# A change to a kernel

A Trainium2 kernel in Tile. Each change is traced through the code before it is run; then its result is given, and at the end why.

## The inputs

From the reference program:

~~~python
D_MODEL = 1024
BATCH = 1
SEQ = 1024
DEPTH = 2
N_A_LAYERS = DEPTH // 2
N_B_LAYERS = DEPTH - N_A_LAYERS
GDN_HEADS = 8
GDN_DK = 128
GDN_DV = 128
GDN_KDIM = GDN_HEADS * GDN_DK
GDN_VDIM = GDN_HEADS * GDN_DV
QKV_DIM = 2 * GDN_KDIM + GDN_VDIM
GDN_PROJ_DIM = QKV_DIM + GDN_VDIM + 2 * GDN_HEADS
CONV_WIDTH = 4
CHUNK = 64
SB_HEADS = 8
SB_DH = D_MODEL // SB_HEADS
SB_DIM = SB_HEADS * SB_DH
Q_BLOCK = 128
D_FF = -(-8 * D_MODEL // (3 * 256)) * 256
EPS = 1e-6
kernel_name = "yoco_gated_deltanet_stick_breaking"
_drawn_inputs = setup_inputs
def setup_inputs(seed: int = 0) -> dict:
    key = jax.random.key(seed)
    ks = jax.random.split(key, 17)
    f32 = jnp.float32
    def dense(k, shape, fan_in, scale=1.0):
        return jax.random.normal(k, shape, f32) * (scale * fan_in ** -0.5)
    def gain(k, shape):
        return 1.0 + 0.02 * jax.random.normal(k, shape, f32)
    out_scale = (2 * DEPTH) ** -0.5
    x = jax.random.normal(ks[0], (BATCH, SEQ, D_MODEL), f32)
    attn_norm = gain(ks[1], (DEPTH, D_MODEL))
    ffn_norm = gain(ks[2], (DEPTH, D_MODEL))
    gdn_w_in = dense(ks[3], (N_A_LAYERS, D_MODEL, GDN_PROJ_DIM), D_MODEL)
    gdn_conv_w = jax.random.normal(ks[4], (N_A_LAYERS, CONV_WIDTH, QKV_DIM), f32) * CONV_WIDTH ** -0.5
    gdn_a_log = jnp.log(jax.random.uniform(ks[5], (N_A_LAYERS, GDN_HEADS), f32, 1.0, 16.0))
    dt = jnp.exp(jax.random.uniform(ks[6], (N_A_LAYERS, GDN_HEADS), f32,
                                    math.log(1e-3), math.log(1e-1)))
    gdn_dt_bias = dt + jnp.log(-jnp.expm1(-dt))
    gdn_o_gain = gain(ks[7], (N_A_LAYERS, GDN_DV))
    gdn_w_out = dense(ks[8], (N_A_LAYERS, GDN_VDIM, D_MODEL), GDN_VDIM, out_scale)
    kv_norm = gain(ks[9], (D_MODEL,))
    w_kv = dense(ks[10], (D_MODEL, 2 * SB_DIM), D_MODEL)
    k_gain = gain(ks[11], (SB_DH,))
    sb_w_q = dense(ks[12], (N_B_LAYERS, D_MODEL, SB_DIM), D_MODEL)
    sb_q_gain = gain(ks[13], (N_B_LAYERS, SB_DH))
    sb_w_out = dense(ks[14], (N_B_LAYERS, SB_DIM, D_MODEL), SB_DIM, out_scale)
    ffn_w_gu = dense(ks[15], (DEPTH, D_MODEL, 2 * D_FF), D_MODEL)
    ffn_w_down = dense(ks[16], (DEPTH, D_FF, D_MODEL), D_FF, out_scale)
    return {"x": x, "attn_norm": attn_norm, "ffn_norm": ffn_norm,
            "gdn_w_in": gdn_w_in, "gdn_conv_w": gdn_conv_w, "gdn_a_log": gdn_a_log,
            "gdn_dt_bias": gdn_dt_bias, "gdn_o_gain": gdn_o_gain, "gdn_w_out": gdn_w_out,
            "kv_norm": kv_norm, "w_kv": w_kv, "k_gain": k_gain,
            "sb_w_q": sb_w_q, "sb_q_gain": sb_q_gain, "sb_w_out": sb_w_out,
            "ffn_w_gu": ffn_w_gu, "ffn_w_down": ffn_w_down}
def setup_inputs(seed=0):
    import zlib
    import numpy as np
    out = dict(_drawn_inputs(seed))
    spreads = {}
    factors = {'attn_norm': 5.203,
     'ffn_norm': 4.965,
     'gdn_o_gain': 8.0,
     'kv_norm': 23.269,
     'k_gain': 22.451,
     'sb_q_gain': 22.782}
    for name, (base, spread) in spreads.items():
        noise = np.random.default_rng([zlib.crc32(name.encode()), seed]).standard_normal(out[name].shape)
        drawn = base * np.exp(spread * noise) if base else spread * noise
        out[name] = __import__('jax').numpy.asarray(drawn.astype(out[name].dtype))
    for name, factor in factors.items():
        out[name] = (out[name] * factor).astype(out[name].dtype)
    return out
~~~

## The kernel

This version passes the check below. Parts that the changes do not touch are left out, as marked.

~~~python
from contextlib import ExitStack
import concourse.bass as bass
import concourse.tile as tile
from concourse import mybir
from concourse.masks import make_identity
from concourse._compat import with_exitstack
F32 = mybir.dt.float32
F32R = mybir.dt.float32r
U8 = mybir.dt.uint8
AF = mybir.ActivationFunctionType
ALU = mybir.AluOpType
AX = mybir.AxisListType
PSUM = bass.MemoryType.PSUM
DRAM = bass.MemoryType.DRAM
P = 128
# ... lines 16 to 38 left out
):
    nc = tc.nc
    act, dve, pool, pe, sp = nc.scalar, nc.vector, nc.gpsimd, nc.tensor, nc.sync
    x2, out2 = x[0], out[0]
    S, D = x2.shape
    NT = S // P
    KT = D // P
    H = gdn_a_log.shape[1]
    CW = gdn_conv_w.shape[1]
    NU = gdn_conv_w.shape[2] // P
    FF = ffn_w_down.shape[1]
    NF = FF // P
    HB = S // 2
    NTH = NT // 2
    DK = P
    def pool_(name, bufs=1, space=None):
# ... lines 55 to 57 left out
    main = pool_("main")
    pu = pool_("pu", 3, PSUM)
    pi = pool_("pi", 5, PSUM)
    dpool = pool_("dpool", 1, DRAM)
    def u_tile():
        return pu.tile([P, HB], F32, tag="u", name="ups")
    def i_tile(shape=(P, 4, P)):
        return pi.tile(list(shape), F32, tag="i", name="ips")
    def n_tile(shape=(P, S)):
        return main.tile(list(shape), F32, tag="n", name="n", bufs=4)
    def x_tile(dt=F32R):
        return main.tile([P, HB], dt, tag="x", name="x", bufs=4 * KT)
# ... lines 70 to 79 left out
    def split(raw, tag, bufs, shape=None, where=None):
        shape = list(raw.shape) if shape is None else shape
        where = main if where is None else where
        hi = where.tile(shape, F32R, tag=tag, name=tag + "h", bufs=bufs)
        lo = where.tile(shape, F32R, tag=tag, name=tag + "l", bufs=bufs)
        act.copy(hi, raw)
        dve.tensor_tensor(lo, raw, hi, op=ALU.subtract)
        return hi, lo
    def raw_tile(shape):
        return main.tile(shape, F32, tag="raw", name="raw", bufs=3)
    def col_raw(w2, c0):
        raw = raw_tile([P, KT, P])
        sp.dma_start(raw, w2[:, c0 : c0 + P].rearrange("(kt p) c -> p kt c", p=P))
        return raw
    def col_unit(w2, c0, gain=None):
        raw = col_raw(w2, c0)
# ... lines 96 to 100 left out
    def row_unit(w2, r, tag, bufs, where):
        raw = raw_tile([P, D])
        sp.dma_start(raw, w2[r * P : (r + 1) * P, :])
        return split(raw, tag, bufs, where=where)
    def proj_steps(xT, w, take, m=P):
        for hf in range(2):
            yield from proj_half(xT, w, take, hf, m)
    def proj_half(xT, w, take, hf, m=P):
        wh, wl = w
        o = u_tile()[:m]
        for kt in range(KT):
# ... lines 112 to 124 left out
    class Lookahead:
        def __init__(self, units, load, ahead=2):
            self.todo, self.load, self.ready = list(units), load, []
            self.fill(ahead)
# ... lines 129 to 131 left out
        def get(self):
            w = self.ready.pop(0)
            self.fill(1)
            return w
    def run(gen):
        for _ in gen:
            pass
# ... lines 139 to 157 left out
    class Norm:
        def __init__(self, gain, odd_act=True):
            self.gain, self.odd_act, self.xT, self.hn, self.todo = gain, odd_act, [], [], []
        def tile(self, ht):
            n = n_tile()
            ss = main.tile([P, 1], F32, tag="nss", name="nss", bufs=4)
            act.activation(n, ht, AF.Square, scale=float(D) ** -0.5, accum_out=ss)
            (pool if self.odd_act else dve).tensor_scalar(ss, ss, EPS, None, op0=ALU.add)
            power = pool.tensor_tensor(ss, ss, mhalf[:, 0:1], op=ALU.pow)
            if self.odd_act and len(self.hn) % 2:
                act.activation(n, ht, AF.Copy, scale=ss)
            else:
                self.behind = (power, dve.tensor_scalar(n, ht, ss, None, op0=ALU.mult))
            self.hn.append(n)
        def half(self, n=KT):
            if not self.todo:
                self.xT.append([])
                self.todo, self.hn = [(self.hn, kt) for kt in range(KT)], []
            for hn, kt in self.todo[:n]:
                ps = i_tile()
                for j in range(NTH):
                    pe.transpose(ps[:, j, :], hn[j][:, kt * P : (kt + 1) * P], ident)
                xh, xl = x_tile(), x_tile()
                psf = ps.rearrange("p a b -> p (a b)")
                if self.gain is None:
                    act.copy(xh, psf)
                    dve.tensor_tensor(xl, psf, xh, op=ALU.subtract)
                else:
                    g = self.gain[:, kt : kt + 1]
                    act.activation(xh, psf, AF.Copy, scale=g)
                    dve.scalar_tensor_tensor(xl, psf, g, xh, op0=ALU.mult, op1=ALU.subtract)
                self.xT[-1].append((xh, xl))
            self.todo = self.todo[n:]
# ... lines 191 to 196 left out
    def down_steps(hid, w, put):
        n = len(hid)
        for t in range(NT):
            hf, c = divmod(t, NTH)
            sl = slice(c * P, (c + 1) * P)
            for nh in range(2):
                ns = slice(nh * HB, (nh + 1) * HB)
                ps = u_tile()
                for i in range(n):
                    ah, al = hid[i][hf]
# ... lines 207 to 209 left out
                    pe.matmul(ps, al[:, sl], wh[:, ns], start=False, stop=i == n - 1)
                put(t, nh, ps)
                yield 642 * n
    def out_load(oT, hd, n=S):
        raw = raw_tile([P, S])
        sp.dma_start(raw[:, :n], oT[hd][:, :n])
        return raw
    def out_hid(oT, heads, raws=None, last=None):
        hid = [[] for _ in heads]
        if raws is None:
            raws = [out_load(oT, hd, S if last is None or hd != heads[-1] else HB) for hd in heads]
        for hf in range(2):
            for parts, raw in zip(hid, raws):
                src = raw[:, hf * HB : (hf + 1) * HB]
                if last is not None and hf == 1 and parts is hid[-1]:
                    src = last
                ah, al = x_tile(), x_tile()
                act.copy(ah, src)
                (dve, pool)[hf].tensor_tensor(al, src, ah, op=ALU.subtract)
                parts.append((ah, al))
        return hid
    def out_rows(w2, heads, hp=None):
        return [row_unit(w2, hd, "w", 4, main) if hp is None else row_unit(w2, hd, "W", NW, hp) for hd in heads]
    def with_next(steps, fn, *args):
        out = []
        def gen():
            for i, cost in enumerate(steps):
                yield cost
                if i == NT - 1:
                    out.append(fn(*args))
        return out, gen()
    def add_into(acc):
        fresh = not acc
        def put(t, nh, ps):
            if fresh:
                if nh == 0:
                    acc.append([])
                acc[t].append(x_tile(F32))
                act.copy(acc[t][nh], ps)
            else:
                dve.tensor_tensor(acc[t][nh], acc[t][nh], ps, op=ALU.add)
        return put
    def add_rows(acc, src):
        def put(t, nh, ps):
            add(t, nh, ps)
            if nh == 0:
                rows[0] = n_tile()
                sp.dma_start(rows[0][:, :D], src[t * P : (t + 1) * P, :])
            pool.tensor_tensor(acc[t][nh], acc[t][nh], rows[0][:, nh * HB : (nh + 1) * HB], op=ALU.add)
        add, rows = add_into(acc), [None]
        return put
    def final_put(acc, h, done):
        def put(t, nh, ps):
            hs = h[t][:, nh * HB : (nh + 1) * HB]
# ... lines 264 to 270 stand in the diff
            self.hp, self.t = hp, {}
        def __getitem__(self, t):
            if t not in self.t:
                self.t[t] = self.hp.tile([P, D], F32, tag="W", name="h", bufs=NW)
            return self.t[t]
    def keep_rows(norm, dst):
        def done(t, nh, ht):
            if nh == 1:
# ... lines 279 to 284 stand in the diff
            self.hp = hp
            self.X = {n: [None] * 4 for n in ("11", "21", "T1", "T2", "T3", "T4", "22")}
            self.raw, self.nhalf = {}, 0
        def x2(self, dt=F32R):
            return self.hp.tile([P, HB], dt, tag="x2", name="x2", bufs=NX2)
        def columns(self, hn, kt):
            ps = i_tile()
            for j in range(NTH):
                pe.transpose(ps[:, j, :], hn[j][:, kt * P : (kt + 1) * P], ident)
# ... lines 294 to 311 stand in the diff
                if not self.todo:
# ... lines 313 to 342 stand in the diff
            it = self.items(i)
            key, start = {1: ("B", True), 6: ("B", False), 7: ("B", False), 4: ("B", False),
                          2: ("A", True), 5: ("C", True), 3: ("C", False)}[p]
            if start:
                self.bank[i, key] = i_tile((P, HB)) if key == "B" else u_tile()
            ps = self.bank[i, key]
            it.products(p, ps, start, p in (2, 3, 4))
            if p == 2 and not out:
# ... lines 351 to 413 stand in the diff
                for j in range(4):
                    triple(ps, (wh[:, j], wl[:, j]), x[j], start and j == 0, stop and j == 3)
            def e1(self, ps):
                self.t1 = ev()
                act.copy(self.t1, ps)
            def c11(self, ps):
                self.sg = n_tile()
                s = self.sg[:, 0:HB]
                dve.tensor_tensor(s, self.t1, ps, op=ALU.add)
                act.activation(s, s, AF.Silu)
            def u2(self, ps):
                self.t2 = ev()
                act.copy(self.t2, ps)
            def p5(self, ps):
                pass
            def u3(self, ps, c):
                self.t3 = ev()
                act.copy(self.t3, ps)
                dve.tensor_tensor(self.t3, self.t3, c, op=ALU.add)
# ... lines 433 to 583 stand in the diff
            if after is None:
# ... lines 585 to 642 stand in the diff
        HALVES = {"et": 3, "kd": 3, "tmp": 3, "sz": 3, "tm": 1, "ot": 1}
        def half(tag):
            return gp.tile([P, 4, P], F32, tag=tag, name=tag, bufs=HALVES.get(tag, 2))
        def y_tile():
            return gp.tile([P, S], F32, tag="y", name="y", bufs=7)
        xs = [y_tile() for _ in range(NT)]
        def load_x(t):
            sp.dma_start(xs[t], x2[t * P : (t + 1) * P, :])
        load_x(0)
        NR1 = CW * NU
        vec1, vec2 = (half("gb")[:, 0, :] for _ in range(2))
        sp.dma_start(vec1[0:NR1], gdn_conv_w[0].rearrange("w (u p) -> (w u) p", p=P))
        rows2 = []
        for src in (attn_norm, ffn_norm, kv_norm, gdn_o_gain, k_gain, sb_q_gain):
            ap = src if len(src.shape) == 1 else src.rearrange("a b -> (a b)")
            rows2.append(ap.rearrange("(r p) -> r p", p=P))
        offs, r0 = [], 0
        for i, ap in enumerate(rows2):
            if i % 2 == 0:
                load_x(1 + i // 2)
            sp.dma_start(vec2[r0 : r0 + ap.shape[0]], ap)
            offs.append(r0)
            r0 += ap.shape[0]
        NR2 = r0
        wab = half("sz").rearrange("p a (b c) -> p (a b) c", c=64)
        dve.memset(wab, 0.0)
        wi = gdn_w_in[0]
        c_ab = 4 * H * P
        for k, c in ((0, 0), (1, 32)):
            sp.dma_start(wab[:, :, c : c + H],
                         wi[:, c_ab + k * H : c_ab + (k + 1) * H].rearrange("(kt p) c -> p kt c", p=P))
        al8 = gp.tile([64, 2], F32, name="al8")
        sp.dma_start(al8[32 : 32 + H, 0:1], gdn_a_log[0].unsqueeze(1))
        sp.dma_start(al8[32 : 32 + H, 1:2], gdn_dt_bias[0].unsqueeze(1))
        first = {"q": 0, "k": H, "v": 2 * H, "z": 3 * H}
        units = [(hd, n) for hd in range(H) for n in "kvqz"]
        raw0 = col_raw(wi, first["k"] * P)
        for t in range(NTH, NT):
            load_x(t)
        vps = i_tile((P, 2, P))
        pe.transpose(vps[:, 0, :NR1], vec1[0:NR1], ident[:NR1, :NR1])
        pe.transpose(vps[:, 1, :NR2], vec2[0:NR2], ident[:NR2, :NR2])
        convc = cpool.tile([P, NR1], F32, name="convc")
        gains = cpool.tile([P, NR2], F32, name="gains")
        def gain_cols(i, j, n):
            return gains[:, offs[i] + j * n : offs[i] + (j + 1) * n]
        g_attn = [gain_cols(0, j, KT) for j in range(2)]
# ... lines 690 to 692 left out
        norm = Norm(g_attn[0], False)
        xT = norm.xT
        for t in range(NTH):
            norm.tile(xs[t])
# ... lines 697 to 708 left out
        for t in range(NTH, NT):
            norm.tile(xs[t])
# ... lines 711 to 721 left out
        BB = 16
# ... lines 723 to 740 left out
        rows = y_tile()[:64]
# ... lines 742 to 768 left out
        def small(tag, bufs=4):
# ... lines 770 to 791 left out
        def prep_k_steps(hd, hf):
# ... lines 793 to 831 left out
            for b in range(NB):
                src = adv[b * BB : (b + 1) * BB, :].rearrange("s x -> (s x)")
# ... lines 834 to 868 left out
        def scan_steps(hd, hf):
# ... lines 870 to 882 left out
            pairs = [(slice(b, b + 32), slice(b + 32, b + 64)) for b in (0, 64)]
# ... lines 884 to 953 left out
        pend, last_og = [], [None]
# ... lines 955 to 981 left out
        act.activation(sp2, sp2, AF.Exp, scale=-1.0)
# ... lines 983 to 985 left out
        dve.tensor_tensor_scan(rows[A8], cmask[A8], sp1[A8], 0.0, op0=ALU.mult, op1=ALU.add)
# ... lines 987 to 1007 left out
        items = [(hd, hf) for hd in range(H) for hf in range(2)]
# ... lines 1009 to 1017 left out
        def filler():
# ... lines 1019 to 1023 left out
            hid = out_hid(oT0, groups[0], raws)
# ... lines 1025 to 1045 left out
    def mixer_tail(groups, oT, w2, acc, hp, done, before=(), last=None):
# ... lines 1047 to 1055 left out
    with tc.tile_pool(name="ffn0", bufs=1) as hp:
        norm = PairNorm(g_ffn[0], hp)
# ... lines 1058 to 1063 left out
        xT = norm1.xT
    oT1 = dpool.tile([H, P, S], F32, name="oT1")
    with tc.tile_pool(name="sba", bufs=1) as ap_:
# ... lines 1067 to 1143 left out
            def rows(hf):
                hs = slice(hf * HB, (hf + 1) * HB)
                tf = transpose_half(f, hf).rearrange("p a b -> p (a b)")
                act.copy(hi[:, hs], tf)
                dve.tensor_tensor(lo[:, hs], tf, hi[:, hs], op=ALU.subtract)
                return 436
# ... lines 1150 to 1238 left out
        order = list(sb_order())
# ... lines 1240 to 1242 left out
        src = {"q": (sb_w_q[0], 0, g_attn[1]), "k": (w_kv, 0, g_kv), "v": (w_kv, H, g_kv)}
        units = [(hd, n) for hd in range(H) for n in "kqv"]
# ... lines 1245 to 1289 left out
    with tc.tile_pool(name="ffn1", bufs=1) as hp:
        norm = PairNorm(g_ffn[1], hp)
# ... lines 1292 to 1297 left out
_OUTS = [((1, 1024, 1024), 'float32')]
def kernel(**inputs):
# ... lines 1300 to 1306 left out
    for name in _INS:
        a = _np.ascontiguousarray(inputs[name])
        arrays[f"in_{name}_dram"] = a
        args.append(nc.dram_tensor(f"in_{name}_dram", a.shape, _mybir.dt.from_np(a.dtype), kind="ExternalInput").ap())
    for i, (shape, dtype) in enumerate(_OUTS):
        dt = _mybir.dt.from_np(_np.dtype(dtype))
        args.append(nc.dram_tensor(f"out_{i}_dram", shape, dt, kind="ExternalOutput").ap())
# ... lines 1314 to 1316 left out
    got = tuple(r.results[0][f"out_{i}_dram"] for i in range(len(_OUTS)))
    return got[0]
~~~

## The check

Each version is built for the chip and then run in the instruction-level simulator with its race detector on. The run must end, and the outputs must be finite and agree with the reference within bounds. A version can fail by a data race, a semaphore race, a deadlock, NaN or inf, wrong values, a read of memory that it has not written, or a refusal by the build. The simulator fills memory that was never written with NaN and refuses most reads of bytes that still belong to an earlier tile. Tile gives a tile its slot at its first write; tiles of one tag take their slots in the order in which the code first writes them, while other ready work may be reordered; a deadlock over slots is found when the kernel is built.

## Change 1, to the kernel above

~~~diff
--- before.py
+++ after.py
@@ -264,7 +264,7 @@
             dve.tensor_tensor(hs, hs if acc is None else acc[t][nh], ps, op=ALU.add)
             done(t, nh, h[t])
         return put
-    NW = 8
+    NW = 10
     NX2 = 24
     class Rows:
         def __init__(self, hp):
@@ -279,6 +279,10 @@
                 sp.dma_start(dst[t * P : (t + 1) * P, :], ht)
             norm.row(t, nh, ht)
         return done
+    def parts_of(src, hi, lo):
+        act.copy(hi, src)
+        dve.tensor_tensor(lo, src, hi, op=ALU.subtract)
+        return hi, lo
     class PairNorm(Norm):
         def __init__(self, gain, hp):
             super().__init__(gain)
@@ -294,18 +298,15 @@
             return ps.rearrange("p a b -> p (a b)")
         def parts(self, name, j, src, tile_=None):
             tile_ = x_tile if tile_ is None else tile_
-            hi, lo = tile_(), tile_()
-            act.copy(hi, src)
-            dve.tensor_tensor(lo, src, hi, op=ALU.subtract)
-            self.X[name][j] = (hi, lo)
+            self.X[name][j] = parts_of(src, tile_(), tile_())
         def half(self, n=KT):
+            g = lambda kt: self.gain[:, kt : kt + 1]
             if self.nhalf == 0:
                 if not self.todo:
                     self.todo, self.hn = [(self.hn, kt) for kt in range(KT)], []
                 for hn, kt in self.todo[:n]:
-                    ps = self.columns(hn, kt)
                     r = self.x2(F32)
-                    act.activation(r, ps, AF.Copy, scale=self.gain[:, kt : kt + 1])
+                    act.activation(r, self.columns(hn, kt), AF.Copy, scale=g(kt))
                     self.raw[kt] = r
                     self.parts(("11", "21")[kt // 4], kt % 4, r, self.x2)
                 self.todo = self.todo[n:]
@@ -313,30 +314,31 @@
                     self.nhalf = 1
                 return
             hn, self.hn = self.hn, []
-            rr, tt = [], []
+            rr = [self.hp.tile([P, 2, HB], F32, tag="W", name="r2", bufs=NW) for _ in range(4)]
+            tt = []
             for j in range(4):
-                r = self.hp.tile([P, 2, HB], F32, tag="W", name="r2", bufs=NW)
-                act.activation(r[:, 0], self.columns(hn, j), AF.Copy, scale=self.gain[:, j : j + 1])
-                act.activation(r[:, 1], self.columns(hn, 4 + j), AF.Copy, scale=self.gain[:, 4 + j : 5 + j])
+                r = rr[j]
+                act.activation(r[:, 0], self.columns(hn, j), AF.Copy, scale=g(j))
                 t1, t2 = x_tile(F32), x_tile(F32)
-                dve.tensor_tensor(t1, r[:, 0], self.raw[j], op=ALU.subtract)
+                pool.tensor_tensor(t1, r[:, 0], self.raw[j], op=ALU.subtract)
+                act.activation(r[:, 1], self.columns(hn, 4 + j), AF.Copy, scale=g(4 + j))
                 dve.tensor_tensor(t2, r[:, 1], t1, op=ALU.subtract)
-                self.parts("T2", j, t2)
-                rr.append(r)
                 tt.append((t1, t2))
             for j in range(4):
-                self.parts("T1", j, tt[j][0])
+                self.parts("T2", j, tt[j][1])
             for j in range(4):
                 pool.tensor_tensor(rr[j][:, 0], rr[j][:, 1], rr[j][:, 0], op=ALU.subtract)
-                self.parts("T3", j, rr[j][:, 0])
+                self.parts("T1", j, tt[j][0])
             for j in range(4):
                 t2 = tt[j][1]
                 pool.tensor_tensor(t2, self.raw[4 + j], t2, op=ALU.subtract)
-                self.parts("T4", j, t2, self.x2 if j % 2 else x_tile)
+                self.parts("T3", j, rr[j][:, 0])
             for j in range(4):
                 self.parts("22", j, rr[j][:, 1], self.x2 if j % 2 else x_tile)
-    class Wino:
-        ORDER = (1, 2, -4, 6, -3, 5, 7)
+            for j in range(4):
+                self.parts("T4", j, tt[j][1], self.x2 if j % 2 else x_tile)
+    class Seven:
+        ORDER = (1, -3, -4, 6, 2, 5, 7)
         def __init__(self, items):
             self.items, self.bank = items, {}
         def step(self, i, p, out=True):
@@ -351,63 +353,55 @@
                 return
             {1: it.e1, 2: it.c11, 6: it.u2, 5: it.p5, 7: lambda q: it.u3(q, self.bank[i, "C"]),
              4: it.c21, 3: it.c12}[p](ps)
-        def order(self, n, first=()):
-            seq = list(first)
-            for i in range(2 if first else 0, n):
-                for p in self.ORDER:
-                    if p > 0:
-                        seq.append((i, p))
-                    elif i > 0:
-                        seq.append((i - 1, -p))
-            return seq + [(n - 1, 3), (n - 1, 4)]
     def triple(ps, a, b, start, stop):
         (ah, al), (bh, bl) = a, b
         pe.matmul(ps, ah, bh, start=start, stop=False, skip_group_check=True)
         pe.matmul(ps, ah, bl, start=False, stop=False, skip_group_check=True)
         pe.matmul(ps, al, bh, start=False, stop=stop, skip_group_check=True)
-    def ffn(norm, rows, w_gu, w_down, hp, done, after=None):
+    def ffn(norm, rows, w_gu, w_down, hp, done, after=None, sizes=(1, 2, 2, 2, 2, 2)):
         X = norm.X
         NPAIR = NF // 2
-        def w4(dt=F32R, where=None):
-            if where is None:
-                return hp.tile([P, 2, 4, P], dt, tag="W", name="w", bufs=NW)
-            return where.tile([P, 2, 4, P], dt, tag="w", name="w", bufs=4)
+        def W(dt=F32):
+            return hp.tile([P, 2, 4, P], dt, tag="W", name="w", bufs=NW)
+        def mw(dt=F32R):
+            return main.tile([P, 2, 4, P], dt, tag="w", name="w", bufs=4)
         def ev():
-            return hp.tile([P, HB], F32, tag="ev", name="ev", bufs=5)
-        def parts(src, dst):
-            hi, lo = dst(), dst()
-            act.copy(hi, src)
-            dve.tensor_tensor(lo, src, hi, op=ALU.subtract)
-            return hi, lo
+            return hp.tile([P, HB], F32, tag="ev", name="ev", bufs=4)
         hid = {}
-        hsum = [dpool.tile([4, P, 7, P], F32, name="hsum") for _ in range(NPAIR)]
+        hsa = [dpool.tile([4, P, 8, P], F32, name="hsa") for _ in range(NPAIR)]
+        hsb = [dpool.tile([4, P, 3, P], F32, name="hsb") for _ in range(NPAIR)]
         class Unit:
             XN = {1: "11", 2: "21", 3: "22", 4: "T4", 5: "T1", 6: "T2", 7: "T3"}
             def __init__(self, i):
                 self.i, self.w, self.sg = i, {}, None
-            def load(self):
-                self.g = col_raw(w_gu, self.i * P)
-                self.u = col_raw(w_gu, FF + self.i * P)
-            def prep(self):
-                g = self.g.rearrange("p (a b) c -> p a b c", a=2)
-                u = self.u.rearrange("p (a b) c -> p a b c", a=2)
-                hi, lo = parts(g, lambda: w4(F32R, main))
-                self.w[1], self.w[2] = (hi[:, 0], lo[:, 0]), (hi[:, 1], lo[:, 1])
-                yield
-                s = w4(F32)
-                pool.tensor_tensor(s[:, 0], u[:, 0], u[:, 1], op=ALU.add)
-                pool.tensor_tensor(s[:, 1], s[:, 0], g[:, 0], op=ALU.subtract)
-                hi, lo = parts(s, w4)
-                self.w[5], self.w[6] = (hi[:, 0], lo[:, 0]), (hi[:, 1], lo[:, 1])
-                yield
-                r = w4(F32)
-                pool.tensor_tensor(r[:, 0], g[:, 0], u[:, 0], op=ALU.subtract)
-                pool.tensor_tensor(r[:, 1], g[:, 1], s[:, 1], op=ALU.subtract)
-                hi, lo = parts(r, w4)
-                self.w[7], self.w[3] = (hi[:, 0], lo[:, 0]), (hi[:, 1], lo[:, 1])
-                yield
-                self.w[4] = parts(u[:, 1], lambda: hp.tile([P, 4, P], F32R, tag="a22", name="a22", bufs=2))
-                yield
+            def load_u(self):
+                self.u = col_raw(w_gu, FF + self.i * P).rearrange("p (a b) c -> p a b c", a=2)
+            def load_g(self):
+                self.g = col_raw(w_gu, self.i * P).rearrange("p (a b) c -> p a b c", a=2)
+            def sum12(self):
+                self.s = W()
+                pool.tensor_tensor(self.s[:, 0], self.u[:, 0], self.u[:, 1], op=ALU.add)
+                pool.tensor_tensor(self.s[:, 1], self.s[:, 0], self.g[:, 0], op=ALU.subtract)
+            def sum34(self):
+                self.r = W()
+                pool.tensor_tensor(self.r[:, 0], self.g[:, 0], self.u[:, 0], op=ALU.subtract)
+                pool.tensor_tensor(self.r[:, 1], self.g[:, 1], self.s[:, 1], op=ALU.subtract)
+            def both(self, a, b, src, tile_):
+                hi, lo = parts_of(src, tile_(F32R), tile_(F32R))
+                self.w[a], self.w[b] = (hi[:, 0], lo[:, 0]), (hi[:, 1], lo[:, 1])
+            def one(self, a, src):
+                t = W(F32R)
+                self.w[a] = parts_of(src, t[:, 0], t[:, 1])
+            def split12(self):
+                self.both(5, 6, self.s, W)
+            def split_g(self):
+                self.both(1, 2, self.g, mw)
+            def split3(self):
+                self.one(7, self.r[:, 0])
+            def split4(self):
+                self.one(3, self.r[:, 1])
+            def split22(self):
+                self.one(4, self.u[:, 1])
             def products(self, p, ps, start, stop):
                 wh, wl = self.w[p]
                 x = X[self.XN[p]]
@@ -433,151 +427,182 @@
             def c21(self, ps):
                 s = self.sg[:, 0:HB]
                 dve.tensor_tensor(s, s, ps, op=ALU.mult)
+                hid[self.i] = self.sg[:, :S].rearrange("p (c b x) -> p c b x", b=2, x=P)
             def c12(self, ps):
                 s = self.sg[:, HB:S]
                 dve.tensor_tensor(s, self.t2, ps, op=ALU.add)
                 act.activation(s, s, AF.Silu)
                 pool.tensor_tensor(s, s, self.t3, op=ALU.mult)
-                hid[self.i] = self.sg
+        def put(dst, k, src):
+            sp.dma_start(dst[:, :, k, :].rearrange("c p x -> p c x"), src)
+        def sums0():
+            v = [hid.pop(k) for k in range(2)]
+            for b in range(2):
+                hi = mw()
+                for k in range(2):
+                    s = v[k][:, :, b]
+                    act.copy(hi[:, k], s)
+                    dve.tensor_tensor(s, s, hi[:, k], op=ALU.subtract)
+                yield
+                for k in range(2):
+                    put(hsa[0], 2 * b + k, hi[:, k].bitcast(F32))
+                    put(hsa[0], 4 + 2 * b + k, v[k][:, :, b])
+                yield
         def sums(q):
-            v = [hid.pop(2 * q + k)[:, :S].rearrange("p (c b x) -> p c b x", b=2, x=P) for k in range(2)]
-            dst = hsum[q]
-            def put(k, src):
-                sp.dma_start(dst[:, :, k, :].rearrange("c p x -> p c x"), src)
-            put(0, v[0][:, :, 0])
-            put(1, v[1][:, :, 0])
-            put(5, v[1][:, :, 1])
-            s = w4(F32)
+            v = [hid.pop(2 * q + k) for k in range(2)]
+            s = W()
             pool.tensor_tensor(s[:, 0], v[0][:, :, 1], v[1][:, :, 1], op=ALU.add)
             pool.tensor_tensor(s[:, 1], s[:, 0], v[0][:, :, 0], op=ALU.subtract)
-            put(2, s[:, 1])
-            put(3, s[:, 0])
             yield
-            r = w4(F32)
+            r = W()
             pool.tensor_tensor(r[:, 0], v[0][:, :, 0], v[0][:, :, 1], op=ALU.subtract)
             pool.tensor_tensor(r[:, 1], v[1][:, :, 0], s[:, 1], op=ALU.subtract)
-            put(4, r[:, 0])
-            put(6, r[:, 1])
+            put(hsb[q], 1, v[1][:, :, 1])
             yield
-        units = {}
-        def unit(i):
-            return units[i]
-        def ahead():
-            for i in range(1, NF):
-                if i + 1 < NF:
-                    units[i + 1] = Unit(i + 1)
-                    units[i + 1].load()
-                if i > 1:
-                    yield
-                    if i > 3 and i % 2 == 0:
-                        yield from sums(i // 2 - 2)
-                    else:
-                        yield
-                        yield
-                yield from units[i].prep()
-            yield from sums(NPAIR - 2)
-        gs = [list(range(NPAIR % 2))] if NPAIR % 2 else []
-        gs += [[q, q + 1] for q in range(NPAIR % 2, NPAIR, 2)]
-        KS = {1: 0, 2: 1, 6: 2, 5: 3, 7: 4, 4: 5, 3: 6}
+            hi = mw()
+            act.copy(hi, s)
+            dve.tensor_tensor(s, s, hi, op=ALU.subtract)
+            put(hsb[q], 0, r[:, 0])
+            put(hsb[q], 2, r[:, 1])
+            yield
+            h2 = mw()
+            for k in range(2):
+                act.copy(h2[:, k], v[k][:, :, 0])
+                dve.tensor_tensor(v[k][:, :, 0], v[k][:, :, 0], h2[:, k], op=ALU.subtract)
+            for k in range(2):
+                put(hsa[q], 2 + k, hi[:, k].bitcast(F32))
+                put(hsa[q], 6 + k, s[:, k])
+            yield
+            for k in range(2):
+                put(hsa[q], k, h2[:, k].bitcast(F32))
+                put(hsa[q], 4 + k, v[k][:, :, 0])
+            yield
+        gs, q0 = [], 0
+        for n in sizes:
+            gs.append(list(range(q0, q0 + n)))
+            q0 += n
+        NB_ = 4 * len(gs)
         h = Rows(hp)
         wd = [{} for _ in gs]
-        hs = {}
-        def wd_tiles(gi):
-            k = [0]
-            def get():
-                n, k[0] = k[0], k[0] + 1
-                if (len(gs) - 1 - gi) % 2 == 0:
-                    own = not 16 <= n < 20
-                else:
-                    own = n >= 20
-                if own:
-                    return hp.tile([P, HB], F32R, tag="x2", name="wd", bufs=NX2)
-                return x_tile()
-            return get
-        def down_prep(gi):
-            get = wd_tiles(gi)
-            pairs = []
-            for q in gs[gi]:
-                r = [raw_tile([P, 2, HB]) for _ in range(2)]
+        tiles, hA, hB = {}, {}, {}
+        def wd_tile(gi):
+            n = tiles.get(gi, 0)
+            tiles[gi] = n + 1
+            if gi == 0 or ((n >= 20) if gi % 2 == 0 else not 16 <= n < 20):
+                return hp.tile([P, HB], F32R, tag="x2", name="wd", bufs=NX2)
+            return x_tile()
+        class Right:
+            def __init__(self, gi, q):
+                self.gi, self.q, self.w = gi, q, {}
+                wd[gi][q] = self.w
+            def load(self):
+                self.r = [raw_tile([P, 2, HB]) for _ in range(2)]
                 for k in range(2):
-                    sp.dma_start(r[k].rearrange("p a b -> p (a b)"), w_down[(2 * q + k) * P : (2 * q + k + 1) * P, :])
-                pairs.append((q, r))
-                t1, t2 = ev(), ev()
-                pool.tensor_tensor(t1, r[0][:, 1], r[0][:, 0], op=ALU.subtract)
-                pool.tensor_tensor(t2, r[1][:, 1], t1, op=ALU.subtract)
-                w = wd[gi][q] = {}
-                w[1] = parts(r[0][:, 0], get)
-                yield
-                w[2] = parts(r[1][:, 0], get)
-                w[6] = parts(t2, get)
-                yield
-                t3, t4 = ev(), ev()
-                pool.tensor_tensor(t3, r[1][:, 1], r[0][:, 1], op=ALU.subtract)
-                pool.tensor_tensor(t4, r[1][:, 0], t2, op=ALU.subtract)
-                w[5] = parts(t1, get)
-                w[7] = parts(t3, get)
-                yield
-                w[4] = parts(t4, get)
-                w[3] = parts(r[1][:, 1], get)
-                yield
-        def hid_load(gi, c):
-            n, last = len(gs[gi]), gi == len(gs) - 1
-            out = []
-            for a, b in ((0, 4), (4, 7)):
-                raw = (raw_tile([P, 2, 4, P]) if last else n_tile((P, 2, 4, P)))[:, :n, : b - a]
-                for k, q in enumerate(gs[gi]):
-                    sp.dma_start(raw[:, k], hsum[q][c][:, a:b, :])
-                if a == 0:
-                    hi, lo = parts(raw, lambda: w4(F32R, main)[:, :n])
-                    out += [(hi[:, :, k], lo[:, :, k]) for k in range(4)]
-                else:
-                    for m in range(0, b - a, 2):
-                        e = min(2, b - a - m)
-                        hi, lo = parts(raw[:, :, m : m + e],
-                                       lambda: x_tile().rearrange("p (a b c) -> p a b c", a=2, b=2)[:, :n, :e])
-                        out += [(hi[:, :, k], lo[:, :, k]) for k in range(e)]
-            hs[gi, c] = out
+                    r0 = (2 * self.q + k) * P
+                    sp.dma_start(self.r[k].rearrange("p a b -> p (a b)"), w_down[r0 : r0 + P, :])
+            def sums(self):
+                r = self.r
+                self.src = {11: r[0][:, 0], 12: r[0][:, 1], 21: r[1][:, 0], 22: r[1][:, 1]}
+                if self.gi == 0:
+                    return
+                t, s = (W().rearrange("p a b c -> p a (b c)") for _ in range(2))
+                pool.tensor_tensor(t[:, 0], r[0][:, 1], r[0][:, 0], op=ALU.subtract)
+                pool.tensor_tensor(t[:, 1], r[1][:, 1], t[:, 0], op=ALU.subtract)
+                pool.tensor_tensor(s[:, 0], r[1][:, 1], r[0][:, 1], op=ALU.subtract)
+                pool.tensor_tensor(s[:, 1], r[1][:, 0], t[:, 1], op=ALU.subtract)
+                self.src = {1: r[0][:, 0], 2: r[1][:, 0], 3: r[1][:, 1], 5: t[:, 0], 6: t[:, 1], 7: s[:, 0],
+                            4: s[:, 1]}
+            def split(self, *ps):
+                for p in ps:
+                    self.w[p] = parts_of(self.src[p], wd_tile(self.gi), wd_tile(self.gi))
+        rights = {(gi, k): Right(gi, q) for gi, g in enumerate(gs) for k, q in enumerate(g)}
+        def right(gi, k, what, *a):
+            r = rights.get((gi, k))
+            if r is not None:
+                getattr(r, what)(*a)
+        def hid_load(b):
+            if b >= NB_:
+                return
+            gi, c = divmod(b, 4)
+            g = gs[gi]
+            if gi == 0:
+                hA[b] = [mw().rearrange("p a b x -> p (a b) x")]
+                sp.dma_start(hA[b][0].bitcast(F32), hsa[0][c])
+                return
+            hA[b] = [mw().rearrange("p a b x -> p (a b) x") for _ in g]
+            for t, q in zip(hA[b], g):
+                sp.dma_start(t.bitcast(F32), hsa[q][c])
+            raw = (raw_tile([P, 2, 4, P]) if gi == len(gs) - 1 and after is not None else n_tile((P, 2, 4, P)))
+            hB[b] = raw[:, : len(g), :3]
+            for k, q in enumerate(g):
+                sp.dma_start(hB[b][:, k], hsb[q][c])
+        def hid_split(b):
+            if b not in hB:
+                return
+            raw, out = hB[b], []
+            n = raw.shape[1]
+            for m, e in ((0, 2), (2, 1)):
+                hi, lo = parts_of(raw[:, :, m : m + e],
+                                  *(x_tile().rearrange("p (a b c) -> p a b c", a=2, b=2)[:, :n, :e] for _ in range(2)))
+                out += [(hi[:, :, k], lo[:, :, k]) for k in range(e)]
+            hB[b] = out
+        def rows_load(c):
+            for t in (2 * c, 2 * c + 1):
+                sp.dma_start(h[t], rows[t * P : (t + 1) * P, :])
         class Block:
-            def __init__(self, gi, c):
-                self.gi, self.c = gi, c
+            KA = {1: 0, 2: 1, 5: 2, 6: 3}
+            KB = {7: 0, 4: 1, 3: 2}
+            def __init__(self, b):
+                self.b = b
+                self.gi, self.c = divmod(b, 4)
+            def plain(self, p):
+                odd, nh = p // 10 - 1, p % 10 - 1
+                ps = u_tile() if odd == nh else i_tile((P, HB))
+                t, w = hA[self.b][0], wd[0][gs[0][0]]
+                for k in range(2):
+                    m = 2 * odd + k
+                    triple(ps, (t[:, m], t[:, 4 + m]), w[10 * (k + 1) + nh + 1], k == 0, k == 1)
+                (self.via if p == 21 else self.into)(ps, odd, nh)
             def products(self, p, ps, start, stop):
-                ah, al = hs[self.gi, self.c][KS[p]]
                 g = gs[self.gi]
                 for k, q in enumerate(g):
-                    triple(ps, (ah[:, k], al[:, k]), wd[self.gi][q][p], start and k == 0, stop and k == len(g) - 1)
-            def rows(self, odd, nh):
-                t = 2 * self.c + odd
-                return t, h[t][:, nh * HB : (nh + 1) * HB]
-            def via(self, ps, *to):
-                e = hp.tile([P, HB], F32, tag="a22", name="e", bufs=2)
+                    if p in self.KA:
+                        t, m = hA[self.b][k], self.KA[p]
+                        left = t[:, m], t[:, 4 + m]
+                    else:
+                        left = tuple(v[:, k] for v in hB[self.b][self.KB[p]])
+                    triple(ps, left, wd[self.gi][q][p], start and k == 0, stop and k == len(g) - 1)
+            def half(self, odd, nh):
+                return h[2 * self.c + odd][:, nh * HB : (nh + 1) * HB]
+            def via(self, ps, odd, nh):
+                e = ev()
                 act.copy(e, ps)
-                for odd, nh in to:
-                    _, d = self.rows(odd, nh)
-                    pool.tensor_tensor(d, d, e, op=ALU.add)
-            def into(self, ps, odd, nh, last=True):
-                t, d = self.rows(odd, nh)
+                d = self.half(odd, nh)
+                pool.tensor_tensor(d, d, e, op=ALU.add)
+            def into(self, ps, odd, nh):
+                d = self.half(odd, nh)
                 dve.tensor_tensor(d, d, ps, op=ALU.add)
-                if self.gi == len(gs) - 1 and last:
-                    finish(t, nh)
+            def finish(self, odd, nh):
+                if self.gi == len(gs) - 1:
+                    finish(2 * self.c + odd, nh)
             def e1(self, ps):
-                if self.gi == 0:
-                    for t in (2 * self.c, 2 * self.c + 1):
-                        sp.dma_start(h[t], rows[t * P : (t + 1) * P, :])
-                self.via(ps, (0, 0))
+                self.into(ps, 0, 0)
             def c11(self, ps):
                 self.into(ps, 0, 0)
+                self.finish(0, 0)
             def u2(self, ps):
-                self.via(ps, (0, 1))
+                self.via(ps, 0, 1)
             def p5(self, ps):
-                self.into(ps, 1, 1, False)
+                self.into(ps, 1, 1)
             def u3(self, ps, c):
-                self.via(ps, (1, 1))
-                if self.gi == len(gs) - 1:
-                    finish(2 * self.c + 1, 1)
+                self.via(ps, 1, 1)
+                self.finish(1, 1)
             def c21(self, ps):
                 self.into(ps, 1, 0)
+                self.finish(1, 0)
             def c12(self, ps):
                 self.into(ps, 0, 1)
+                self.finish(0, 1)
         got = {}
         def finish(t, nh):
             got[t] = got.get(t, 0) + 1
@@ -585,58 +610,186 @@
                 done(t, nh, h[t])
             elif got[t] == 2:
                 done(t, 1, h[t])
-                if got.get(t ^ 1) == 2:
-                    after.tile(h[t & ~1])
-                    after.tile(h[t | 1])
-        blocks = {}
-        def block(i):
-            if i not in blocks:
-                blocks[i] = Block(*divmod(i, 4))
-            return blocks[i]
-        def down_ahead():
-            for gi in range(len(gs)):
-                for c in range(4):
-                    k = 4 * gi + c + 1
-                    if k < 4 * len(gs):
-                        hid_load(*divmod(k, 4))
-                    yield
-                    if gi + 1 < len(gs) and c >= 2:
-                        if c == 2:
-                            nxt = down_prep(gi + 1)
-                        for _ in range(5):
-                            next(nxt, None)
-                            yield
-                    else:
-                        for _ in range(5):
-                            yield
-                    yield
+                after.tile(h[t])
+        units = [Unit(i) for i in range(NF)]
+        blocks = [Block(b) for b in range(NB_)]
+        items = units + blocks
+        pend = []
+        def beside_unit(i, s):
+            u = units[i]
+            j = units[i + 1] if i + 1 < NF else None
+            if s == 0:
+                if j:
+                    j.sum12()
+                else:
+                    right(0, 0, "sums")
+                if i > 1:
+                    u.split3()
+            elif s == 1:
+                if i > 1:
+                    u.split4()
+            elif s == 2:
+                if j:
+                    j.split22()
+            elif s == 3:
+                if j:
+                    j.sum34()
+                    if i + 2 < NF:
+                        units[i + 2].load_u()
+                if i % 2 == 0 and i >= 2:
+                    pend.append(sums(i // 2 - 1) if i > 2 else sums0())
+            elif s == 5:
+                if j:
+                    j.split_g()
+            elif s == 6:
+                if j:
+                    j.split12()
+                    if i + 2 < NF:
+                        units[i + 2].load_g()
+            if pend and s >= 3:
+                next(pend[0], None)
+            if i == NF - 2 and s == 6:
+                right(0, 0, "load")
+            if i == NF - 1:
+                if s == 1:
+                    right(0, 0, "split", 11, 21)
+                elif s == 2:
+                    right(0, 0, "split", 12, 22)
+                    right(1, 0, "load")
+                elif s == 4:
+                    hid_load(0)
+                    rows_load(0)
+                elif s == 5:
+                    right(1, 0, "sums")
+                elif s == 6:
+                    right(1, 0, "split", 1, 6)
+        def beside_block(b, s):
+            gi, c = divmod(b, 4)
+            if gi == 0:
+                if b == 0 and s == 2:
+                    pend.append(sums(NPAIR - 1))
+                if s == 0:
+                    hid_load(b + 1)
+                    if c < 3:
+                        rows_load(c + 1)
+                if b == 0 and s == 1:
+                    right(1, 0, "split", 2, 5)
+                elif b == 0 and s == 3:
+                    right(1, 0, "split", 7)
+                elif b == 0 and s == 5:
+                    right(1, 0, "split", 3, 4)
+                    right(1, 1, "load")
+                elif c == 1 and s == 1:
+                    right(1, 1, "sums")
+                elif c == 2 and s == 0:
+                    right(1, 1, "split", 1)
+                elif c == 2 and s == 3:
+                    right(1, 1, "split", 6)
+                elif c == 3 and s == 1:
+                    right(1, 1, "split", 2)
+                elif c == 3 and s == 3:
+                    hid_split(4)
+            else:
+                if c == 0:
+                    if s == 0:
+                        right(gi, 1, "split", 5, 7)
+                    elif s == 2:
+                        right(gi, 1, "split", 3, 4)
+                    elif s == 3:
+                        right(gi + 1, 0, "load")
+                elif c == 1:
+                    if s == 0:
+                        right(gi + 1, 0, "sums")
+                    elif s == 1:
+                        right(gi + 1, 0, "split", 1, 6)
+                    elif s == 3:
+                        right(gi + 1, 0, "split", 2, 5)
+                    elif s == 5:
+                        right(gi + 1, 0, "split", 7)
+                elif c == 2:
+                    if s == 0:
+                        right(gi + 1, 0, "split", 3, 4)
+                    elif s == 1:
+                        right(gi + 1, 1, "load")
+                    elif s == 4:
+                        right(gi + 1, 1, "sums")
+                elif c == 3:
+                    if s == 0:
+                        right(gi + 1, 1, "split", 1, 6)
+                    elif s == 2:
+                        right(gi + 1, 1, "split", 2)
+                if s == 1:
+                    hid_load(b + 1)
+                elif s == 5:
+                    hid_split(b + 1)
+            if pend:
+                next(pend[0], None)
+            if after is not None and (after.todo or len(after.hn) == NTH and not after.xT):
+                after.half(1)
+        run_ = Seven(lambda i: items[i])
+        units[0].load_u()
+        units[0].load_g()
+        units[0].sum12()
+        units[0].split_g()
+        units[1].load_u()
+        units[0].sum34()
+        units[0].split12()
+        units[0].split22()
+        units[0].split3()
+        units[0].split4()
+        run_.step(0, 1)
+        run_.step(0, 2, False)
+        units[1].load_g()
+        units[1].split22()
+        units[1].split_g()
+        run_.step(1, 1)
+        run_.step(1, 2, False)
+        norm.half()
         for i in range(2):
-            units[i] = Unit(i)
-            units[i].load()
-        run(units[0].prep())
-        pieces = ahead()
-        wino = Wino(unit)
-        first = [(0, 1), (0, 2), None, (0, 6), (0, 5), (0, 7), (1, 1), (1, 2), (0, 4), (1, 6), (0, 3), (1, 5), (1, 7)]
-        for k, s in enumerate(wino.order(NF, first)):
-            if s is None:
-                norm.half()
-                units[0].c11(wino.bank[0, "A"])
-                continue
-            wino.step(*s, k > 2)
-            if k > 2:
-                next(pieces, None)
-        run(pieces)
-        run(sums(NPAIR - 1))
-        run(down_prep(0))
-        hid_load(0, 0)
-        pieces = down_ahead()
-        wino = Wino(block)
-        for k, s in enumerate(wino.order(4 * len(gs))):
-            wino.step(*s)
-            next(pieces, None)
-            if after is not None and k >= 7 * (4 * len(gs) - 2) + 5 and len(after.xT) == 0 or \
-                    after is not None and after.todo:
-                after.half(1)
+            units[i].c11(run_.bank[i, "A"])
+        units[1].sum12()
+        run_.step(0, 6)
+        units[1].sum34()
+        units[2].load_u()
+        run_.step(0, 5)
+        units[1].split12()
+        run_.step(0, 7)
+        units[1].split3()
+        run_.step(1, 6)
+        units[2].load_g()
+        run_.step(0, 3)
+        units[1].split4()
+        units[2].sum12()
+        run_.step(0, 4)
+        units[2].split22()
+        run_.step(1, 5)
+        units[2].split_g()
+        units[2].sum34()
+        run_.step(1, 7)
+        units[2].split12()
+        units[3].load_u()
+        units[3].load_g()
+        for i in range(2, len(items)):
+            if i < NF:
+                order_ = Seven.ORDER
+            elif i < NF + 4:
+                order_ = (11, *((-3, -4) if i == NF else ()), 21, 12, 22)
+            else:
+                order_ = Seven.ORDER if i > NF + 4 else (1, 6, 2, 5, 7)
+            for s, p in enumerate(order_):
+                if p > 10:
+                    items[i].plain(p)
+                else:
+                    run_.step(*((i, p) if p > 0 else (i - 1, -p)))
+                if i < NF:
+                    beside_unit(i, s)
+                else:
+                    for s_ in ((0, 1), (2,), (3, 4), (5,), (6,))[s] if len(order_) == 5 else (s,):
+                        beside_block(i - NF, s_)
+            if pend and next(pend[0], 1) is not None:
+                pend.pop(0)
+        for p in (3, 4):
+            run_.step(len(items) - 1, p)
     oT0 = dpool.tile([H, P, S], F32, name="oT0")
     gcd = dpool.tile([H, S], F32, name="gcd")
     with tc.tile_pool(name="gdn", bufs=1) as gp:
~~~

### Trace

1. The diff, hunk by hunk.
 - `NW` goes from 8 to 10: tag "W" gets two more 4 KiB slots.
 - `parts_of` replaces the body of `parts`: act copy, then dve subtract.
 - `PairNorm.half`: `rr` tiles are named at the start; `t1` moves to pool; the order of splits becomes T2, T1, T3, 22, T4 (it was T2, T1, T3, T4, 22). Tags "x", "x2", "W".
 - `Wino` becomes `Seven`, with `ORDER = (1, -3, -4, 6, 2, 5, 7)`; PSUM keys A, B, C are unchanged.
 - `Unit`: loads and splits become separate methods. "a22" goes away, "ev" drops from 5 to 4, and main's "w" holds the g split.
 - `sums0`/`sums`: DRAM `hsa` (8 planes) and `hsb` (3 planes) replace `hsum`; in `hsa` high and low parts are stored already split.
 - Down phase: `sizes` (1, 2, 2, 2, 2, 2), `Right`, `hid_load`, `hid_split`, `Block.plain`, `finish` per row.
 - `beside_unit`, `beside_block`, a prologue and the main loop.

2. Sizes. D_FF is 11*256 = 2816, so NF = 22 and NPAIR = 11. `sizes` sums to 11, giving six groups and `NB_` = 24. KT = 8, so tag "x" has `bufs=4 * KT` = 32 slots, and NX2 = 24.

3. Does space still close? Visible tags per partition, at the tile shapes printed: n 16384, x 65536, raw 12288, w 16384, W 40960, x2 49152, ev 8192, for 208896 bytes. The usable figure in the Trainium skill's SBUF page, about 208 KiB, is 212992. The change adds 8192 for W and removes 2048 (ev) and 4096 (a22), a net 2048. About 4096 bytes remain for ident, gains, convc, the small statistics and whatever is on left-out lines: gains is 43*4 = 172, convc 96*4 = 384, and an identity of 128 floats is 512. Some constants are on left-out lines; nothing printed overflows.

4. New operands on pool. `pool.tensor_tensor(t1, r[:, 0], self.raw[j], ...)` reads "W" and "x2" and writes "x", all SBUF. `via` reads `e` and `h`, both SBUF. PSUM operands stay on act and dve, as the Trainium skill's PSUM page requires, since GpSimd cannot touch PSUM. Closed.

5. Seven's sums. B accumulates p1, p6, p7, p4; C accumulates p5, then p3. With the new order, `u3` at p7 reads C after p5 of the same item, and -3 and -4 come in the next item after p7. `c12` uses t2 = p1+p6 plus p5+p3. `c11` at p2 adds t1 = p1. Algebra and banks hold; "ev" holds at most t2, t3 of item i-1 and t1 of item i, three of four.

6. Tag "W" in the prologue. Live when `norm.half()` comes: unit 0's split12 (2), split22, split3, split4, which is 5, plus unit 1's split22, making 6. Four `rr` bring it to 10 of 10. `s` and `r` of unit 0 are already dead. It fits exactly. Middle trip, i = 4: six at entry, s and split3 make 8; `sums(1)` takes it to 10 at s = 4, and p5 has released two before split12 at s = 6. Down phase: eight `h` rows plus t and s of `right(1, 1, "sums")` make 10, and the splits that free t and s need only x/x2 slots. Closed.

7. Tag "x2" in `half`. First pass: 8 raw plus 16 parts make 24 of 24. Second pass: raw[0..3] die with the t1 subtracts, giving 4 slots for "22" at j = 1, 3; raw[4..7] die with `pool.tensor_tensor(t2, self.raw[4 + j], t2, ...)`, giving 4 for T4 at j = 1, 3. It fits.

8. Tag "x" in the same pass, with 32 slots. `t1, t2 = x_tile(F32), x_tile(F32)` takes 8. T2 takes 8 more (16), T1 takes 8 (24), and its four t1 sources then die (20). T3 takes 8 (28). "22" at j = 0 and 2 uses `x_tile`: 4 more, 32. The live set is T1 8, T2 8, T3 8, "22" 4 and t2[0..3] 4, which is every slot.

9. Can T4 then be written? The last loop is `self.parts("T4", j, tt[j][1], self.x2 if j % 2 else x_tile)`. Its source is t2[j], itself an "x" tile. j = 0 wants two "x" slots when none is free. Might other ready work release some? j = 1 and j = 3 write to "x2" and do not depend on j = 0, so they may go ahead; they release t2[1] and t2[3]. Then j = 0 takes those two and releases t2[0].

10. j = 2 follows. Its `hi` takes the slot of t2[0]. Its `lo` is written by `dve.tensor_tensor(lo, src, hi, ...)`, which still reads src = t2[2]. Count: T1, T2, T3 are 24, "22" is 4, T4 j = 0 is 2, `hi` is 1 and t2[2] is 1, so 32. `lo` is a 33rd tile, and t2[2] cannot be released before `lo` is written.

11. Can any of the other 31 be released first? X entries are read by `products` through `x = X[self.XN[p]]` for every unit up to 21, so they live until the last unit. Unit 0's p = 4 reads T4, waits for `lo`, and keeps its B bank. Every unit needs p = 4 on T4, and B tiles come from five "i" slots, so unit 21's products cannot all run without it. The wait closes a cycle: `lo` waits for an X tile's release, that release waits for unit 21, and unit 21 waits for T4.

12. Did the former order face the same count? T4 came when "x" held 24 + 4 = 28, took 4 to 32 with every source still held, then all t2 died; "22" came last from `rr`, which is tag "W", and took the freed four. The peak was exactly 32. The swap of the two loops turns the peak into 33, so the count agrees with the former code fitting.

13. Remaining places, briefly. Raw slots: in the loop, u of item j dies at sum34, before `load_u` of the next; three suffice. Tag "n": two v tiles plus sg of item i, three of four. `hsa[0]` gets planes 0-3 and 4-7 from `sums0`; `hsb[q]` gets 0, 1, 2, matching KB's planes s-difference users 7, 4, 3. No earlier fault appears there.

14. Weighing. The slot cycle of steps 9 to 11 does not depend on schedule: even the most favourable reordering ends one tile short in tag "x". It lies in the first `norm.half()` second pass of ffn0, and a slot deadlock is found while the kernel is built, before any data is computed. The forecast is a deadlock at build.

Verdict before the run: it deadlocks (chance of passing: 4 in 100).

### Result

The version deadlocked.

~~~text
DeadlockException: Deadlock detected!
Tile x_7915 (needed by I-7917, InstTensorTensor from kernel.py::284) is waiting for a slot of tag 'x' (without tag= or offset=, a tile's tag is its name) of pool 'main' (bufs=32); all of that tag's slots are held by x_7809, x_7834, x_7835, x_7838, x_7839, x_7842, x_7843, x_7846, x_7847, x_7851, x_7852, x_7856, x_7857, x_7861, x_7862, x_7866, x_7867, x_7871, x_7872, x_7876, x_7877, x_7881, x_7882, x_7886, x_7887, x_7890, x_7891, x_7898, x_7899, x_7906, x_7907, x_7914.
Tile raw_8299 (needed by I-8300, InstDMACopy from kernel.py::92) is waiting for a slot of tag 'raw' (without tag= or offset=, a tile's tag is its name) of pool 'main' (bufs=3); all of that tag's slots are held by raw_8079, raw_8153, raw_8221.
Tile w_8296 (needed by I-8297, InstTensorTensor from kernel.py::387) is waiting for a slot of tag 'W' of pool 'ffn0' (bufs=10); all of that tag's slots are held by w_7692, w_7731, w_8035, w_8133, w_8217, w_8218, w_8242, w_8245, w_8263, w_8279.
If the tiles on a line above must be live at the same time, raise bufs= for their tag or give some of them another tag.
  line 1467, in kernel: with _tile.TileContext(nc) as tc:
~~~

## Trying a fix

Step 10, with the count of step 8, found it: `x_7915` is the `lo` of T4 at j = 2, line 284's subtract; `x_7914` is its `hi`, `x_7809` its source `tt[2][1]`. The raw and W lines follow from unit 0's blocked p = 4.

~~~diff
--- before.py
+++ after.py
@@ -335,7 +335,7 @@
                 self.parts("T3", j, rr[j][:, 0])
             for j in range(4):
+                self.parts("T4", j, tt[j][1], self.x2 if j % 2 else x_tile)
+            for j in range(4):
                 self.parts("22", j, rr[j][:, 1], self.x2 if j % 2 else x_tile)
-            for j in range(4):
-                self.parts("T4", j, tt[j][1], self.x2 if j % 2 else x_tile)
     class Seven:
         ORDER = (1, -3, -4, 6, 2, 5, 7)
~~~

T4 now starts at 28 of 32 "x" slots, peaks at 32 at most and releases all four t2; "22" then fills to 32 from "W" sources. "x2" still ends at 24. The `rr` tiles stay longer, but nothing T4 needs waits for them. W recounts to at most 10 in later trips and in the down phase. Main risk: something later that the deadlock hid, such as the prestored parts loaded through `bitcast(F32)`. Chance of passing: 83 in 100.

The patched version passed the check.

The run confirms that with T4 before "22" the kernel builds and agrees with the reference, and the check found no second fault behind the deadlock; the "raw" and W waits went with it. It was not run on a chip. The patch cures the fault. It gives up one part of the change, the place of "22" before T4: the `rr` tiles are held longer, and the `x_tile` splits of "22" again wait for slots that T4 frees.

## Why change 1 failed

A tile keeps its slot until its last reader is done. A split whose source sits in the tag that it fills therefore needs that source and both outputs at once. This comes from how Tile hands out slots and from the subtract that reads `src` to write `lo`; the message names the waiting tile, the instruction that needs it and the holders. Before the change the loop over T4 stood first, so its sources were gone when "22" came.

On a chip. The build stops while the instructions are being ordered, so no program exists and nothing reaches a chip.

The trace in hindsight. Steps 8 to 10 decided it, and step 12 rightly explains why the former order fitted, which is also the order that the patched version restores. Step 13 has the plane numbers of `hsb` right but misnames the planes: only plane 2 is a difference with `s`. Plane 0 is `v[0][:, :, 0]` less `v[0][:, :, 1]`, and plane 1 is `v[1][:, :, 1]` itself.

The patched version keeps `NW = 10` and the lower "ev" count and passes, which settles the space question of step 3, left partly open because of constants on left-out lines.

To carry over. When a change reorders instructions that fill or nearly fill a tag, recount the tag at each first write, including any source tile that sits in the same tag and cannot be freed until its last reader is done.
